# A change to a kernel

A Trainium2 kernel in raw Bass. Each change is traced through the code before it is run; then its result is given, and at the end why.

## The inputs

From the reference program:

~~~python
D_MODEL = 1024
BATCH = 1
SEQ = 256
DEPTH = 1
NORM_EPS = 1e-6
RWKV_HEAD = 64
RWKV_HEADS = D_MODEL // RWKV_HEAD
RWKV_DIM = RWKV_HEADS * RWKV_HEAD
DECAY_LORA = 64
ICLR_LORA = 64
GATE_LORA = 160
GN_EPS = 64e-5
RWKV_SPLIT = (RWKV_DIM, RWKV_DIM, RWKV_DIM, DECAY_LORA, ICLR_LORA, GATE_LORA)
RWKV_COLS = sum(RWKV_SPLIT)
NSA_HEAD = 64
NSA_HEADS = D_MODEL // NSA_HEAD
NSA_GROUPS = 4
NSA_HPG = NSA_HEADS // NSA_GROUPS
NSA_KV = NSA_GROUPS * NSA_HEAD
CMP_BLOCK = 32
CMP_STRIDE = 16
CMP_HIDDEN = 128
SLC_BLOCK = 64
N_SELECT = 16
WINDOW = 512
Q_BLOCK = 128
NSA_SPLIT = (NSA_HEADS * NSA_HEAD,) + (NSA_KV,) * 6 + (3 * NSA_HEADS,)
NSA_COLS = sum(NSA_SPLIT)
GATE_COLS = 2 * D_MODEL
IN_COLS = RWKV_COLS + NSA_COLS + GATE_COLS
D_FF = ((8 * D_MODEL // 3 + 255) // 256) * 256
CONV_W = 3
NEG_INF = -1e30
TINY = 1e-30
FORCE = 1e9
DEPTH_2 = 2
BLOCK = 128
EPS = 1e-6
HEAD_DIM = 64
SB_HEADS = 8
SW_HEADS = 8
SW_KV_HEADS = 2
SW_GROUP = SW_HEADS // SW_KV_HEADS
def setup_inputs(seed=0):
    out = dict(first_inputs(seed))
    for name, value in second_inputs(seed + 1).items():
        if name != "x":
            out[name + "_2"] = value
    return out
def setup_inputs(seed=0):
    import zlib
    import numpy as np
    out = dict(_drawn_inputs(seed))
    spreads = {}
    factors = {'rwkv_ln_b': 3.568,
     'cmp_pos_k': 8.0,
     'ffn_conv_b': 3.046,
     'attn_norm_2': 6.861,
     'ffn_norm_2': 4.414,
     'even_sinks_2': 8.0,
     'mla_q_norm_2': 8.0,
     'mla_kv_norm_2': 8.0,
     'final_norm_2': 2.842}
    for name, (base, spread) in spreads.items():
        noise = np.random.default_rng([zlib.crc32(name.encode()), seed]).standard_normal(out[name].shape)
        drawn = base * np.exp(spread * noise) if base else spread * noise
        out[name] = __import__('jax').numpy.asarray(drawn.astype(out[name].dtype))
    for name, factor in factors.items():
        out[name] = (out[name] * factor).astype(out[name].dtype)
    return out
~~~

## The kernel

This version passes the check below. Parts that the changes do not touch are left out, as marked.

~~~python
from contextlib import ExitStack
import math
import numpy as np
import concourse.bass as bass
from concourse import mybir
F32 = mybir.dt.float32
F32R = mybir.dt.float32r
I32 = mybir.dt.int32
ALU = mybir.AluOpType
ACT = mybir.ActivationFunctionType
AX = mybir.AxisListType.X
P = 128
S = 256
D = 1024
KT = D // P
NB = S // P
HD = 64
H = D // HD
PAIRS = H // 2
CH = 64
NC = S // CH
GROUPS = 4
HPG = H // GROUPS
N_CMP = (S - 32) // 16 + 1
SB_HEADS = 8
SW_HEADS = 8
Q_RANK, KV_RANK, ROPE = 384, 256, 32
F_FF = 2816
FT = F_FF // P
RING = 4
UNIT = 2048
# ... lines 32 to 34 left out
SCALE = HD ** -0.5
# ... lines 36 to 43 left out
U = {}
N_UNITS = 0
for _name, _n in PLAN:
    U[_name] = N_UNITS
# ... lines 48 to 60 left out
N_SMALL = 0
# ... lines 62 to 69 left out
def build(nc, ins, out):
    weights, aux_d, const_d, small_d, rows_d, swbias_d, x_d, pos_d = ins
    with ExitStack() as ctx:
        def sb(name, shape, dt=F32):
            return ctx.enter_context(nc.sbuf_tensor(name, shape, dt))
        def sem(name):
            return ctx.enter_context(nc.semaphore(name))
        ps = [ctx.enter_context(nc.psum_tensor(f"ps{i}", [P, 512], F32)) for i in range(8)]
        ring = sb("ring", [P, RING, UNIT])
        x = sb("x", [P, NB, D])
        xn = sb("xn", [P, NB, D])
        hT = sb("hT", [P, KT, S])
        oT = sb("oT", [P, KT, S])
        cst = sb("cst", [P, N_CONST])
# ... lines 84 to 90 stand in the diff
        sc = sb("sc", [P, 2, KEYS])
        pT = sb("pT", [P, 2, KEYS])
        mx = sb("mx", [P, 2, 8])
# ... lines 94 to 97 left out
        w_hi, w_lo = sb("w_hi", [P, 2, UNIT], F32R), sb("w_lo", [P, 2, UNIT], F32R)
        h_hi, h_lo = sb("h_hi", [P, KT, S], F32R), sb("h_lo", [P, KT, S], F32R)
# ... lines 100 to 113 left out
        def small(name):
            return sml[:, SO[name][0]:SO[name][1]]
        ident = const("ident")
# ... lines 117 to 197 left out
        unit_done = sem("unit_done")
# ... lines 199 to 202 left out
        out_done = sem("out_done")
        phases = {}
        def phase_end(e):
            phases[id(e)] = phases.get(id(e), 0) + 1
            e.drain().then_inc(phase, 1)
            e.wait_ge(phase, 4 * phases[id(e)])
        def arrived(e, u, i=0, step=RING):
            assert step == RING
            e.wait_ge(slot_full[u % RING], 16 * (u // RING + 1) + 16 * i)
        norms = ["mix", "ffn0", "attn1", "ffn1", "attn2", "ffn2"]
        sq_ready = sem("sq_ready")
        root_ready = sem("root_ready")
# ... lines 215 to 220 stand in the diff
        zs_ready, mixed, cum_ready, exp_ready = map(sem, ("zs_ready", "mixed", "cum_ready", "exp_ready"))
        nrm_ready, bkar_ready, gram, p0_ready = map(sem, ("nrm_ready", "bkar_ready", "gram", "p0_ready"))
        shift_ready = sem("shift_ready")
        q0_mm, q0_ready = sem("q0_mm"), sem("q0_ready")
        pow_mm, pq_ready, z_mm, z_ready = map(sem, ("pow_mm", "pq_ready", "z_mm", "z_ready"))
        r_mm, r_ready, u_mm, u_ready = map(sem, ("r_mm", "r_ready", "u_mm", "u_ready"))
        ds_mm, state_ready = sem("ds_mm"), sem("state_ready")
        y_mm, y_ready, mean_mm, yq_ready, var_mm = map(sem, ("y_mm", "y_ready", "mean_mm", "yq_ready", "var_mm"))
        rstd_root, rwkv_tail = sem("rstd_root"), sem("rwkv_tail")
# ... lines 230 to 240 left out
        ga_ready, gb_done, gb_ready, m_ready, sq2_ready, sum_ready, root2_ready, post_done = map(sem, (
            "ga_ready", "gb_done", "gb_ready", "m_ready", "sq2_ready", "sum_ready", "root2_ready", "post_done"))
        ff_copied, ff_conv, ff_tanh, ff_free, ff_act = map(sem, (
            "ff_copied", "ff_conv", "ff_tanh", "ff_free", "ff_act"))
        w_hi_d, w_hi_p, w_lo_d, w_lo_p, h_hi_ready, act_split = map(sem, (
# ... lines 246 to 249 left out
        for name, n in (("ffn0", FU), ("even", 9), ("even_out", 4), ("ffn1", FU), ("mla", 3), ("mla_out", 4),
                        ("ffn2", FU)):
            SPLIT[name] = n_split
            n_split += n
        def in_steps(e, step, tail=None):
            step(0, 0)
            with e.Fori(0, (FT - 2) // 4) as i:
                for j in range(1, 5):
# ... lines 258 to 264 left out
        WH = UNIT // 2
        e_lo, e_hi, v_out = map(sem, ("e_lo", "e_hi", "v_out"))
# ... lines 267 to 269 left out
        apart = sem("apart")
        swb_in, rope_pos, final_ready = map(sem, ("swb_in", "rope_pos", "final_ready"))
# ... lines 272 to 278 left out
        def _(sp):
            sp.dma_start(x[:], x_d).then_inc(params_in, 16)
            sp.dma_start(cst[:], const_d).then_inc(params_in, 16)
            sp.dma_start(sml[:], small_d).then_inc(params_in, 16)
            for u in range(RING):
                sp.dma_start(ring[:, u, :], weights[u]).then_inc(slot_full[u], 16)
            groups = N_UNITS // RING
            with sp.Fori(1, groups) as i:
                for j in range(RING):
                    sp.wait_ge(unit_done, i * RING + (j - RING + 1))
                    sp.dma_start(ring[:, j, :], weights[i * RING + j]).then_inc(slot_full[j], 16)
# ... lines 290 to 295 stand in the diff
                w = ring[:, u % RING, :].rearrange("p (k c) -> p k c", k=KT)
                for k in range(keys):
                    m = pe.matmul(dst, w[:, k, tile * P:tile * P + width], rhs[:, k, :],
# ... lines 299 to 305 left out
            def transposes(src):
                pe.wait_ge(xn_ready, n_norm.setdefault("pe", 0) + 1)
                n_norm["pe"] += 1
                for k in range(KT):
                    for b in range(NB):
                        m = pe.transpose(ps[4 + k // 2][:, (k % 2) * S + b * P:(k % 2) * S + b * P + P],
                                         src[:, b, k * P:(k + 1) * P], ident)
                    if k % 2:
                        m.then_inc(tr_ready, 1)
            def t_rows(u0, lhs, n_units, i=0):
# ... lines 316 to 328 stand in the diff
                        pe.wait_ge(gb_done, n - 1)
                    u = U["gate_b"] + n
                    arrived(pe, u)
# ... lines 332 to 340 left out
            def attention(insts, n0, fill=iter(()), rate=(0, 0)):
                N = len(insts)
                for s in range(N + 2):
# ... lines 344 to 360 left out
                    if s >= 2:
# ... lines 362 to 365 left out
                        pe.matmul(o[:, 0:HD], pT[:, t % 2, 0:P], values(0), start=True, stop=True)
# ... lines 367 to 390 stand in the diff
                    unit(j, FT // 4)
# ... lines 392 to 417 stand in the diff
            pe.wait_ge(params_in, 48)
# ... lines 419 to 637 left out
            for m in range(4):
                if m >= 2:
                    pe.wait_ge(m_ready, m - 1)
# ... lines 641 to 659 stand in the diff
            w = [t[:, 0, :].rearrange("p (k c) -> p k c", k=KT) for t in (w_hi, w_lo)]
            h = (h_hi, h_lo)
            split_product(ps[0][:, 0:S], [([t[:, k, 0:P] for t in w], [t[:, k, :] for t in h]) for k in range(KT)])
            for b in range(NB):
                m = split_product(ps[2][:, b * P:(b + 1) * P],
                                  [([t[:, k, b * P:(b + 1) * P] for t in h], [t[:, k, P:2 * P] for t in w])
                                   for k in range(KT)])
            m.then_inc(unit_done, 1)
            for n in range(2):
                unit_split("even", 7 + n)
                w = [t[:, 1 - n, :].rearrange("p (k c) -> p k c", k=4) for t in (w_hi, w_lo)]
                for b in range(NB):
                    m = split_product(ps[4 + b][:], [([t[:, 4 * n + k, b * P:(b + 1) * P] for t in h],
                                                      [t[:, k, :] for t in w]) for k in range(4)],
                                      first=n == 0, last=n == 1)
# ... lines 675 to 684 left out
                           for h in range(4)], SW0 + 4 * i)
# ... lines 686 to 701 stand in the diff
# ... lines 702 to 748 left out
# ... lines 749 to 760 stand in the diff
                act.drain()
                for b in range(NB):
                    m = act.activation(xn[:, b, :], src[:, b, :], ACT.Square, accum_out=stat[:, b:b + 1])
                m.then_inc(sq_ready, 1)
                act.drain()
                act.activation(stat[:, 2:4], stat[:, 0:2], ACT.Sqrt, bias=stat[:, 7:8],
                               scale=1.0 / D).then_inc(root_ready, 1)
# ... lines 768 to 778 left out
            def take_mixer(n):
                act.wait_ge(unit_done, U["gate_b"] + n + 1)
                dst, f = (gbT, ACT.Tanh) if n < 4 else (mT, ACT.Copy)
                act.activation(dst[:, 2 * (n % 4):2 * (n % 4) + 2, :].rearrange("p a t -> p (a t)"), ps[6 + n % 2][:], f,
                               scale=0.5 if n < 4 else 1.0).then_inc(gb_done, 1)
            def exponentials(N, n0, before=lambda s: None):
                for s in range(N):
                    before(s)
                    act.wait_ge(max_ready, n0 + s + 1)
                    act.activation(sc[:, s % 2, 0:P], sc[:, s % 2, 0:P], ACT.Exp, bias=mx[:, s % 2, 2:3],
                                   accum_out=mx[:, s % 2, 4:5])
                    act.activation(sc[:, s % 2, P:KEYS], sc[:, s % 2, P:KEYS], ACT.Exp, bias=mx[:, s % 2, 3:4],
# ... lines 791 to 802 stand in the diff
                for q in range(4):
                    act.wait_ge(tr_ready, 4 * n + q + 1)
                    for k in (2 * q, 2 * q + 1):
                        m = act.activation(h_hi[:, k, :], ps[4 + q][:, (k % 2) * S:(k % 2 + 1) * S],
                                           ACT.Copy, scale=1.0 if gain is None else gain[:, k:k + 1])
                    m.then_inc(h_hi_ready, 1)
            def split_unit(u0, m, i=0):
                arrived(act, u0 + m, i)
                act.activation(w_hi[:, m % 2, WH:], ring[:, (u0 + m) % RING, WH:],
                               ACT.Copy).then_inc(w_hi_p, 1)
                act.activation(w_hi[:, m % 2, 0:WH], ring[:, (u0 + m) % RING, 0:WH],
                               ACT.Copy).then_inc(w_hi_d, 1)
            def prepare_out(u0):
                split_unit(u0, 0)
                split_unit(u0, 1)
                split_input(None)
# ... lines 819 to 971 left out
            for s in sorted(due):
                if s >= 4 * HPG * 2:
                    for n in due[s]:
# ... lines 975 to 993 stand in the diff
                src = ps[m % 2][0:HD, :].rearrange("p (a t) -> p a t", a=2)
                dst = (qa, qa, ka, ka, qb, qb, kb)[m]
                if m < 6:
                    act.activation(dst[0:HD, 4 * (m % 2):4 * (m % 2) + 4:2, :], src, ACT.Copy,
                                   scale=1.0 if m in (2, 3) else SCALE).then_inc(e_lo, 1)
                else:
                    act.activation(kb[0:HD, 0, :], src[:, 0, :], ACT.Copy).then_inc(e_lo, 1)
# ... lines 1001 to 1019 left out
            def sink_exponentials(n0):
                for s in range(4):
                    act.wait_ge(max_ready, n0 + s + 1)
                    act.activation(sc[:, s % 2, 0:P], sc[:, s % 2, 0:P], ACT.Exp, bias=mx[:, s % 2, 2:3],
                                   accum_out=mx[:, s % 2, 4:5])
                    act.activation(sc[:, s % 2, P:KEYS], sc[:, s % 2, P:KEYS], ACT.Exp, bias=mx[:, s % 2, 3:4],
                                   accum_out=mx[:, s % 2, 5:6])
                    act.activation(mx[:, s % 2, 6:8], mx[:, s % 2, 2:4], ACT.Exp,
                                   bias=sink_st[:, s % 2:s % 2 + 1]).then_inc(p_ready, 1)
            with act.Fori(0, 2) as i:
                sink_exponentials(SW0 + 4 * i)
# ... lines 1031 to 1045 stand in the diff
                    split_unit(U["mla_down"], 2)
                for t in range(2):
# ... lines 1048 to 1050 left out
                    dst = cq[:, k, :] if k < 3 else ckv[:, k - 3, :]
# ... lines 1052 to 1063 left out
            for t in range(8):
                act.wait_ge(m_ev, H + t + 1)
                act.activation(kmT[0:HD, 2 * t, :], ps[t % 2][0:HD, 0:S], ACT.Copy).then_inc(k_lo, 1)
# ... lines 1067 to 1070 left out
            with act.Fori(0, 4) as i:
                exponentials(4, MLA0 + 4 * i)
# ... lines 1073 to 1085 stand in the diff
                n = n_norm.setdefault("dve", 0)
                n_norm["dve"] += 1
                r = n_norm['root'] = n_norm.get('root', 0) + 1
                dve.wait_ge(root_ready, r)
                dve.reciprocal(stat[:, 4:6], stat[:, 2:4])
                dve.drain()
                for b in range(NB):
                    m = dve.tensor_scalar(xn[:, b, :], src[:, b, :], stat[:, 4 + b:5 + b], None, ALU.mult)
                m.then_inc(xn_ready, 1)
# ... lines 1095 to 1104 left out
            def attention(N, n0, finish, sink=None, middle=None):
                for s in range(N + 2):
# ... lines 1107 to 1135 left out
                    if s >= 2:
                        t = s - 2
                        dve.drain()
# ... lines 1139 to 1161 stand in the diff
                    dve.wait_ge(h_hi_ready, 4 * (n - 1) + q + 1)
                    for k in (2 * q, 2 * q + 1):
                        src = ps[4 + q][:, (k % 2) * S:(k % 2 + 1) * S]
                        if gain is None:
                            dve.tensor_tensor(h_lo[:, k, :], src, h_hi[:, k, :].bitcast(F32), ALU.subtract)
                        else:
                            dve.scalar_tensor_tensor(h_lo[:, k, :], src, gain[:, k:k + 1],
                                                     h_hi[:, k, :].bitcast(F32), ALU.mult, ALU.subtract)
            def split_unit(u0, name, m, i=0):
# ... lines 1171 to 1181 stand in the diff
                split_input(None)
            def ffn_units(u0, n_ffn, body, tail=None):
# ... lines 1184 to 1212 left out
            def ffn_act(u0, n_ffn):
                ffn_units(u0, n_ffn, lambda j, i: gated(n_ffn, j, i, ps[j % 4][:, 0:S], ps[j % 4][:, S:2 * S]))
            dve.drain().then_inc(max_ready, HEAD0)
# ... lines 1216 to 1221 stand in the diff
            dve.memset(lz, 0.0)
# ... lines 1223 to 1454 left out
            for m in range(4):
                dve.wait_ge(unit_done, U["branch_b"] + m + 1)
                two = slice(2 * m, 2 * m + 2)
# ... lines 1458 to 1482 stand in the diff
                src = ps[m % 2][HD:P, :].rearrange("p (a t) -> p a t", a=2)
                dst = (qa, qa, ka, ka, qb, qb, kb)[m]
# ... lines 1485 to 1523 left out
            prepare_out(U["even_out"], "even_out")
# ... lines 1525 to 1549 stand in the diff
            dve.drain()
# ... lines 1551 to 1608 left out
            prepare_out(U["mla_out"], "mla_out")
# ... lines 1610 to 1634 stand in the diff
                pool.wait_ge(w_hi_p, SPLIT[name] + 4 * i + m + 1)
                pool.sem_inc(apart, 1)
                pool.tensor_tensor(w_lo[:, m % 2, WH:], ring[:, (u0 + m) % RING, WH:],
                                   w_hi[:, m % 2, WH:].bitcast(F32), ALU.subtract).then_inc(w_lo_p, 1)
            def ffn_units(u0, n_ffn):
                def split_act(j, i):
                    m = 4 * i + j
                    pool.wait_ge(ff_act, 4 + n_ffn * FT + m + 1)
                    pool.sem_inc(apart, 1)
                    pool.tensor_copy(a_hi[:, m, :], act_f[:, j % 2, :])
                    pool.drain()
                    pool.tensor_tensor(a_lo[:, m, :], act_f[:, j % 2, :], a_hi[:, m, :].bitcast(F32),
                                       ALU.subtract).then_inc(act_split, 1)
                if n_ffn == 0:
                    in_steps(pool, lambda j, i: split_unit(u0, f"ffn{n_ffn}", j + 2, i), split_act)
                else:
                    def step(j, i):
                        split_unit(u0, f"ffn{n_ffn}", j + 2, i)
                        split_act(j, i)
# ... lines 1654 to 1659 stand in the diff
            pool.drain().then_inc(act_split, 2)
# ... lines 1661 to 1697 left out
            def stage(N, n0, query, bias):
                for s in range(N):
# ... lines 1700 to 1704 left out
                    pool.sem_inc(apart, 1)
                    bias(s, j).then_inc(b_staged, 1)
# ... lines 1707 to 1710 left out
            pool.dma_start(grow[:], rows_d[0:1, :].broadcast_to((P, D))).then_inc(row_in, 16)
            pool.wait_ge(gb_done, 8)
# ... lines 1713 to 1729 stand in the diff
                for s in range(4):
                    pool.wait_ge(s_mm, SB0 + 4 * i + s - 1)
                    pool.sem_inc(apart, 1)
# ... lines 1733 to 1736 left out
            with pool.Fori(0, 2) as i:
# ... lines 1738 to 1742 left out
                for s in range(4):
                    j = s % 2
                    pool.wait_ge(s_mm, SW0 + 4 * i + s - 1)
                    pool.sem_inc(apart, 1)
                    pool.tensor_copy(q_st[0:HD, j, :], qb[0:HD, 4 * i + s, :]).then_inc(q_staged, 1)
                    pool.wait_ge(p_ready, SW0 + 4 * i + s - 1)
                    pool.sem_inc(apart, 1)
                    bias(s, j).then_inc(b_staged, 1)
# ... lines 1751 to 1763 stand in the diff
# ... lines 1764 to 1768 left out
            with pool.Fori(0, 4) as i:
                for s in range(4):
                    pool.wait_ge(s_mm, MLA0 + 4 * i + s - 1)
                    pool.sem_inc(apart, 1)
                    pool.tensor_copy(q_st[0:HD + ROPE, s % 2, :], qm[0:HD + ROPE, 4 * i + s, :]).then_inc(q_staged, 1)
# ... lines 1774 to 1787 stand in the diff
# ... lines 1788 to 1824 left out
    cols = lambda a: a.reshape(-1, P).T
# ... lines 1826 to 1897 left out
    small = np.zeros((P, N_SMALL), np.float32)
# ... lines 1899 to 1938 left out
~~~

## The check

Each version is built for the chip and then run in the instruction-level simulator with its race detector on. The run must end, and the outputs must be finite and agree with the reference within bounds. A version can fail by a data race, a semaphore race, a deadlock, NaN or inf, wrong values, a read of memory that it has not written, or a refusal by the build. The simulator fills memory that was never written with NaN and refuses most reads of bytes that still belong to an earlier tile.

## Change 1, to the kernel above

~~~diff
--- before.py
+++ after.py
@@ -84,7 +84,7 @@
         sml = sb("sml", [P, N_SMALL])
         grow = sb("grow", [P, D])
         pos_i = sb("pos_i", [P, S], I32)
-        stat = sb("stat", [P, 8])
+        stat = sb("stat", [P, 20])
         gates = sb("gates", [P, NB, 48])
         q_st = sb("q_st", [P, 2, S])
         b_st = sb("b_st", [P, 2, KEYS])
@@ -215,6 +215,9 @@
         xn_ready = sem("xn_ready")
         tr_ready = sem("tr_ready")
         tr_free = sem("tr_free")
+        rows_mm, x_ready, row_sq, row_rstd, post_sq, post_rstd, xn_dve, xn_act, xT_mm, hi_out, lo_out = map(sem, (
+            "rows_mm", "x_ready", "row_sq", "row_rstd", "post_sq", "post_rstd", "xn_dve", "xn_act", "xT_mm",
+            "hi_out", "lo_out"))
         n_norm = {}
         lora_mm, lora_free, staged, pair_done = map(sem, ("lora_mm", "lora_free", "staged", "pair_done"))
         lora_up, lora_out, kk2_ready, knorm = map(sem, ("lora_up", "lora_out", "kk2_ready", "knorm"))
@@ -290,6 +293,10 @@
             for u in range(groups * RING, N_UNITS):
                 sp.wait_ge(unit_done, u - RING + 1)
                 sp.dma_start(ring[:, u % RING, :], weights[u]).then_inc(slot_full[u % RING], 16)
+            for b in range(NB):
+                sp.wait_ge(final_ready, 2 * b + 2)
+                sp.dma_start(out[:, b, :], xn[:, b, :]).then_inc(out_done, 16)
+            sp.wait_ge(out_done, 32)
         @block.tensor
         def _(pe):
             def f_tile(dst, u, tile, rhs, keys=KT, width=P, inc=None, i=0):
@@ -316,13 +323,31 @@
                 for n in range(n_units):
                     arrived(pe, u0 + n)
                     w = ring[:, (u0 + n) % RING, :].rearrange("p (k c) -> p k c", k=2)
-                    for k in range(2):
-                        for b in range(NB):
-                            for hf in range(2):
+                    last = n == n_units - 1
+                    for b in range(NB):
+                        for hf in range(2):
+                            for k in range(2):
                                 m = pe.matmul(ps[4 + 2 * b + hf][:], lhs[:, 2 * n + k, b * P:(b + 1) * P],
                                               w[:, k, hf * 512:(hf + 1) * 512],
-                                              start=n == 0 and k == 0, stop=n == n_units - 1 and k == 1)
-                    m.then_inc(unit_done, 1)
+                                              start=n == 0 and k == 0, stop=last and k == 1)
+                            if last:
+                                m.then_inc(rows_mm, 1)
+                    if last:
+                        pe.drain().then_inc(unit_done, 1)
+                    else:
+                        m.then_inc(unit_done, 1)
+            def normed(r):
+                for b in range(NB):
+                    pe.wait_ge(xn_dve, 3 * r + 2 * b + 1)
+                    if b == 0:
+                        pe.wait_ge(xn_dve, 3 * r + 2)
+                    for k in range(KT):
+                        if b == 1 and k == KT // 2:
+                            pe.wait_ge(xn_act, r + 1)
+                        m = pe.transpose(ps[k // 2][:, (k % 2) * S + b * P:(k % 2) * S + b * P + P],
+                                         xn[:, b, k * P:(k + 1) * P], ident)
+                        if b == 1 and k % 2:
+                            m.then_inc(xT_mm, 1)
             def mixer_dense():
                 for n in range(8):
                     if n >= 2:
@@ -367,24 +392,36 @@
                         pe.matmul(o[:, HD:2 * HD], pT[:, t % 2, P:2 * P], values(0), start=True, stop=False)
                         pe.matmul(o[:, HD:2 * HD], pT[:, t % 2, 2 * P:3 * P], values(1), start=False,
                                   stop=True).then_inc(o_mm, 1)
-            def split_product(dst, pairs, first=True, last=True):
-                terms = [(l[a], r[b]) for a, b in ((0, 0), (0, 1), (1, 0)) for l, r in pairs]
-                for n, (l, r) in enumerate(terms):
-                    m = pe.matmul(dst, l, r, start=first and n == 0, stop=last and n == len(terms) - 1)
+            def split_product(dst, pairs, first=True, last=True, before=None):
+                for n, (l, r) in enumerate(pairs):
+                    for a, b in ((0, 0), (0, 1), (1, 0)):
+                        if before is not None and a == b:
+                            before(n)
+                        m = pe.matmul(dst, l[a], r[b], start=first and n == 0 and a == b,
+                                      stop=last and n == len(pairs) - 1 and a == 1)
                 return m
+            def input_ready(r):
+                def wait(k):
+                    if k % 2 == 0:
+                        pe.wait_ge(lo_out, 4 * r + k // 2 + 1)
+                return wait
             def ffn_up(u0, n_ffn):
                 w = [t[:].rearrange("p s (k c) -> p s k c", k=KT) for t in (w_hi, w_lo)]
                 h = (h_hi, h_lo)
-                def unit(j, i):
+                def unit(j, i, before=None):
                     pe.wait_ge(ff_act if n_ffn else ff_free, 4 + n_ffn * FT + 4 * i + j - 3)
                     pe.wait_ge(w_lo_d, SPLIT[f"ffn{n_ffn}"] + 4 * i + j + 1)
                     pe.wait_ge(w_lo_p, SPLIT[f"ffn{n_ffn}"] + 4 * i + j + 1)
                     for tile in range(2):
                         m = split_product(ps[j][:, tile * S:(tile + 1) * S],
                                           [([t[:, j % 2, k, tile * P:(tile + 1) * P] for t in w],
-                                            [t[:, k, :] for t in h]) for k in range(KT)])
+                                            [t[:, k, :] for t in h]) for k in range(KT)],
+                                          before=before if tile == 0 else None)
                     m.then_inc(unit_done, 1)
-                with pe.Fori(0, FT // 4) as i:
+                unit(0, 0, before=input_ready(2 * n_ffn))
+                for j in range(1, 4):
+                    unit(j, 0)
+                with pe.Fori(1, FT // 4) as i:
                     for j in range(4):
                         unit(j, i)
                 for j in range(FT % 4):
@@ -392,26 +429,33 @@
             def unit_split(name, m):
                 pe.wait_ge(w_lo_d, SPLIT[name] + m + 1)
                 pe.wait_ge(w_lo_p, SPLIT[name] + m + 1)
-            def split_f_unit(bank, name, m):
+            def split_f_unit(bank, name, m, before=None):
                 unit_split(name, m)
                 w = [t[:].rearrange("p s (k c) -> p s k c", k=KT) for t in (w_hi, w_lo)]
                 for tile in range(2):
                     ins = split_product(bank[:, tile * S:(tile + 1) * S],
                                         [([t[:, m % 2, k, tile * P:(tile + 1) * P] for t in w],
-                                          [t[:, k, :] for t in (h_hi, h_lo)]) for k in range(KT)])
+                                          [t[:, k, :] for t in (h_hi, h_lo)]) for k in range(KT)],
+                                        before=before if tile == 0 else None)
                 ins.then_inc(unit_done, 1)
             def split_rows(name, m0, lhs, n_units, before=lambda n: None):
                 w = [t[:].rearrange("p s (k c) -> p s k c", k=2) for t in (w_hi, w_lo)]
                 for n in range(n_units):
                     before(n)
                     unit_split(name, m0 + n)
+                    done = n == n_units - 1
                     for b in range(NB):
                         for hf in range(2):
                             m = split_product(ps[4 + 2 * b + hf][:],
                                               [([t[:, 2 * n + k, b * P:(b + 1) * P] for t in lhs],
                                                 [t[:, n % 2, k, hf * 512:(hf + 1) * 512] for t in w])
-                                               for k in range(2)], first=n == 0, last=n == n_units - 1)
-                    m.then_inc(unit_done, 1)
+                                               for k in range(2)], first=n == 0, last=done)
+                            if done:
+                                m.then_inc(rows_mm, 1)
+                    if done:
+                        pe.drain().then_inc(unit_done, 1)
+                    else:
+                        m.then_inc(unit_done, 1)
             def ffn_down(n_ffn):
                 split_rows(f"ffn{n_ffn}", FT, (a_hi, a_lo), FT // 2,
                            lambda n: pe.wait_ge(act_split, 2 + n_ffn * FT + 2 * n + 2))
@@ -641,19 +685,15 @@
                 f_unit(ps[m % 2], U["branch_b"] + m, oT)
             pe.wait_ge(m_ready, 4)
             t_rows(U["w_out"], mT, 4)
-            phase_end(pe)
-            transposes(xn)
-            phase_end(pe)
+            normed(0)
             ffn_up(U["up0"], 0)
             ffn_down(0)
-            phase_end(pe)
-            transposes(xn)
-            phase_end(pe)
+            normed(1)
             for m in range(6):
                 if m >= 2:
                     pe.wait_ge(e_lo, m - 1)
                     pe.wait_ge(e_hi, m - 1)
-                split_f_unit(ps[m % 2], "even", m)
+                split_f_unit(ps[m % 2], "even", m, input_ready(1) if m == 0 else None)
             pe.wait_ge(e_lo, 5)
             pe.wait_ge(e_hi, 5)
             unit_split("even", 6)
@@ -686,16 +726,12 @@
             transposes(xn)
             phase_end(pe)
             split_rows("even_out", 0, (h_hi, h_lo), 4)
-            phase_end(pe)
-            transposes(xn)
-            phase_end(pe)
+            normed(2)
             ffn_up(U["up1"], 1)
             ffn_down(1)
-            phase_end(pe)
-            transposes(xn)
-            phase_end(pe)
+            normed(3)
             for m in range(3):
-                split_f_unit(ps[m], "mla", m)
+                split_f_unit(ps[m], "mla", m, input_ready(3) if m == 0 else None)
             pe.wait_ge(m_sq, 1)
             for k in range(3):
                 pe.matmul(ps[4][:, 0:S], ones, csq[:, k, :], start=k == 0, stop=k == 2)
@@ -749,12 +785,9 @@
             transposes(xn)
             phase_end(pe)
             split_rows("mla_out", 0, (h_hi, h_lo), 4)
-            phase_end(pe)
-            transposes(xn)
-            phase_end(pe)
+            normed(4)
             ffn_up(U["up2"], 2)
             ffn_down(2)
-            phase_end(pe)
         @block.scalar
         def _(act):
             def square_rows(src):
@@ -791,12 +824,32 @@
                                    accum_out=mx[:, s % 2, 5:6]).then_inc(p_ready, 1)
             def square_post(n_post):
                 for q in range(4):
-                    m = act.activation(xn[:, q // 2, (q % 2) * 512:(q % 2 + 1) * 512], ps[4 + q][:], ACT.Square,
-                                       accum_out=mx[:, 0, q:q + 1])
-                m.then_inc(sq2_ready, 1)
-                act.wait_ge(sum_ready, n_post + 1)
-                act.activation(stat[:, 2:4], stat[:, 0:2], ACT.Sqrt, bias=stat[:, 7:8],
-                               scale=1.0 / D).then_inc(root2_ready, 1)
+                    act.wait_ge(rows_mm, 4 * n_post + q + 1)
+                    act.activation(xn[:, q // 2, (q % 2) * 512:(q % 2 + 1) * 512], ps[4 + q][:], ACT.Square,
+                                   scale=1.0 / 32, accum_out=stat[:, 8 + q:9 + q]).then_inc(post_sq, 1)
+            def square_x(r):
+                for q in range(4):
+                    act.wait_ge(x_ready, 4 * r + q + 1)
+                    act.activation(xn[:, q // 2, (q % 2) * 512:(q % 2 + 1) * 512],
+                                   x[:, q // 2, (q % 2) * 512:(q % 2 + 1) * 512], ACT.Square,
+                                   scale=1.0 / 32, accum_out=stat[:, 12 + q:13 + q]).then_inc(row_sq, 1)
+            def boundary(r, u_next, gain, n_post=None):
+                act.wait_ge(unit_done, u_next - 1)
+                split_unit(u_next, 0)
+                if n_post is not None:
+                    square_post(n_post)
+                square_x(r)
+                act.wait_ge(row_rstd, 2 * r + 2)
+                act.activation(xn[:, 1, 512:D], x[:, 1, 512:D], ACT.Copy,
+                               scale=stat[:, 5:6]).then_inc(xn_act, 1)
+                act.wait_ge(unit_done, u_next)
+                for q in range(4):
+                    act.wait_ge(xT_mm, 4 * r + q + 1)
+                    for k in (2 * q, 2 * q + 1):
+                        m = act.activation(h_hi[:, k, :], ps[q][:, (k % 2) * S:(k % 2 + 1) * S],
+                                           ACT.Copy, scale=gain[:, k:k + 1])
+                    m.then_inc(hi_out, 1)
+                split_unit(u_next, 1)
             def split_input(gain):
                 n = n_norm.setdefault("act", 0)
                 n_norm["act"] += 1
@@ -975,19 +1028,10 @@
                         take_mixer(n)
             evacuate_even(oT, None)
             phase_end(act)
-            act.wait_ge(unit_done, U["w_out"] + 4)
-            square_post(0)
-            phase_end(act)
-            square_rows(x)
-            split_input(small("g_ffn"))
-            phase_end(act)
+            act.wait_ge(m_ready, 4)
+            boundary(0, U["up0"], small("g_ffn"), n_post=0)
             ffn_conv(U["up0"])
-            act.wait_ge(unit_done, U["down0"] + FT // 2)
-            square_post(1)
-            phase_end(act)
-            square_rows(x)
-            split_input(small("g_attn2")[:, 0:KT])
-            phase_end(act)
+            boundary(1, U["even_f"], small("g_attn2")[:, 0:KT], n_post=1)
             for m in range(7):
                 act.wait_ge(unit_done, U["even_f"] + m + 1)
                 split_unit(U["even_f"], m + 2)
@@ -1031,15 +1075,9 @@
             prepare_out(U["even_out"])
             phase_end(act)
             rest_of(U["even_out"], 4)
-            phase_end(act)
-            square_rows(x)
-            split_input(small("g_ffn2")[:, 0:KT])
-            phase_end(act)
+            boundary(2, U["up1"], small("g_ffn2")[:, 0:KT])
             ffn_tanh(U["up1"], 1)
-            phase_end(act)
-            square_rows(x)
-            split_input(small("g_attn2")[:, KT:2 * KT])
-            phase_end(act)
+            boundary(3, U["mla_down"], small("g_attn2")[:, KT:2 * KT])
             for m in range(3):
                 act.wait_ge(unit_done, U["mla_down"] + m + 1)
                 if m == 0:
@@ -1073,13 +1111,9 @@
             prepare_out(U["mla_out"])
             phase_end(act)
             rest_of(U["mla_out"], 4)
-            phase_end(act)
-            square_rows(x)
-            split_input(small("g_ffn2")[:, KT:2 * KT])
-            phase_end(act)
+            boundary(4, U["up2"], small("g_ffn2")[:, KT:2 * KT])
             ffn_tanh(U["up2"], 2)
-            phase_end(act)
-            square_rows(x)
+            square_x(5)
         @block.vector
         def _(dve):
             def normalise(src):
@@ -1139,23 +1173,40 @@
                         dve.wait_ge(o_mm, n0 + t + 1)
                         finish(t, ps[4 + t % 2])
                 dve.drain()
-            def post_norm(n_post, n_sq):
-                dve.wait_ge(sq2_ready, n_post + 1)
-                dve.tensor_tensor(stat[:, 0:2], mx[:, 0, 0:4:2], mx[:, 0, 1:4:2], ALU.add).then_inc(sum_ready, 1)
-                dve.wait_ge(root2_ready, n_post + 1)
-                dve.reciprocal(stat[:, 4:6], stat[:, 2:4])
+            def post_norm(n_post):
                 dve.wait_ge(row_in, 16 * (n_post + 1))
-                dve.drain()
+                for b in range(NB):
+                    dve.wait_ge(post_rstd, 2 * n_post + b + 1)
+                    for q in (2 * b, 2 * b + 1):
+                        cols = slice((q % 2) * 512, (q % 2 + 1) * 512)
+                        dve.scalar_tensor_tensor(xn[:, b, cols], ps[4 + q][:], stat[:, 2 + b:3 + b],
+                                                 grow[:, cols], ALU.mult, ALU.mult)
+                    for q in (2 * b, 2 * b + 1):
+                        cols = slice((q % 2) * 512, (q % 2 + 1) * 512)
+                        dve.drain()
+                        dve.tensor_tensor(x[:, b, cols], x[:, b, cols], xn[:, b, cols], ALU.add).then_inc(x_ready, 1)
+            def add_rows(r):
                 for q in range(4):
                     cols = slice((q % 2) * 512, (q % 2 + 1) * 512)
-                    dve.scalar_tensor_tensor(xn[:, q // 2, cols], ps[4 + q][:], stat[:, 4 + q // 2:5 + q // 2],
-                                             grow[:, cols], ALU.mult, ALU.mult)
-                dve.drain()
-                dve.tensor_tensor(x[:], x[:], xn[:], ALU.add)
-            def add_rows():
+                    dve.wait_ge(rows_mm, 4 * r + q + 1)
+                    dve.tensor_tensor(x[:, q // 2, cols], ps[4 + q][:], x[:, q // 2, cols],
+                                      ALU.add).then_inc(x_ready, 1)
+            def boundary(r, u_next, name, gain):
+                dve.wait_ge(row_rstd, 2 * r + 1)
+                for hf in range(2):
+                    dve.tensor_scalar(xn[:, 0, hf * 512:(hf + 1) * 512], x[:, 0, hf * 512:(hf + 1) * 512],
+                                      stat[:, 4:5], None, ALU.mult).then_inc(xn_dve, 1)
+                dve.wait_ge(row_rstd, 2 * r + 2)
+                dve.tensor_scalar(xn[:, 1, 0:512], x[:, 1, 0:512], stat[:, 5:6], None, ALU.mult).then_inc(xn_dve, 1)
+                split_unit(u_next, name, 0)
                 for q in range(4):
-                    cols = slice((q % 2) * 512, (q % 2 + 1) * 512)
-                    dve.tensor_tensor(x[:, q // 2, cols], ps[4 + q][:], x[:, q // 2, cols], ALU.add)
+                    dve.wait_ge(hi_out, 4 * r + q + 1)
+                    for k in (2 * q, 2 * q + 1):
+                        m = dve.scalar_tensor_tensor(h_lo[:, k, :], ps[q][:, (k % 2) * S:(k % 2 + 1) * S],
+                                                     gain[:, k:k + 1], h_hi[:, k, :].bitcast(F32),
+                                                     ALU.mult, ALU.subtract)
+                    m.then_inc(lo_out, 1)
+                split_unit(u_next, name, 1)
             def split_input(gain):
                 n = n_norm["dve_split"] = n_norm.get("dve_split", 0) + 1
                 for q in range(4):
@@ -1171,11 +1222,6 @@
                 dve.wait_ge(w_hi_d, SPLIT[name] + 4 * i + m + 1)
                 dve.tensor_tensor(w_lo[:, m % 2, 0:WH], ring[:, (u0 + m) % RING, 0:WH],
                                   w_hi[:, m % 2, 0:WH].bitcast(F32), ALU.subtract).then_inc(w_lo_d, 1)
-            def first_units(u0):
-                for m in range(2):
-                    arrived(dve, u0 + m)
-                    dve.tensor_copy(w_hi[:, m, WH:], ring[:, (u0 + m) % RING, WH:]).then_inc(w_hi_p, 1)
-                    dve.tensor_copy(w_hi[:, m, 0:WH], ring[:, (u0 + m) % RING, 0:WH]).then_inc(w_hi_d, 1)
             def prepare_out(u0, name):
                 split_unit(u0, name, 0)
                 split_unit(u0, name, 1)
@@ -1216,6 +1262,7 @@
             dve.drain().then_inc(pt_ready, HEAD0)
             dve.drain().then_inc(ff_act, 4)
             dve.memset(stat[:, 6:7], 64e-5)
+            dve.memset(stat[:, 16:18], -0.5)
             dve.memset(stat[:, 7:8], 1e-6).then_inc(eps_ready, 1)
             dve.drain().then_inc(pair_done, 1)
             dve.drain().then_inc(mixed, 1)
@@ -1458,25 +1505,13 @@
                 dve.tensor_tensor(gbT[:, two, :], ps[m % 2][:].rearrange("p (a t) -> p a t", a=2), gbT[:, two, :], ALU.mult)
                 dve.drain()
                 dve.tensor_tensor(mT[:, two, :], mT[:, two, :], gbT[:, two, :], ALU.add).then_inc(m_ready, 1)
-            post_norm(0, 0)
-            phase_end(dve)
             for b in range(2):
                 dve.memset(uz[b], 0.0)
-            first_units(U["up0"])
-            normalise(x)
-            split_unit(U["up0"], "ffn0", 0)
-            split_unit(U["up0"], "ffn0", 1)
-            split_input(small("g_ffn"))
-            phase_end(dve)
+            post_norm(0)
+            boundary(0, U["up0"], "ffn0", small("g_ffn"))
             ffn_conv(U["up0"])
-            post_norm(1, 1)
-            phase_end(dve)
-            first_units(U["even_f"])
-            normalise(x)
-            split_unit(U["even_f"], "even", 0)
-            split_unit(U["even_f"], "even", 1)
-            split_input(small("g_attn2")[:, 0:KT])
-            phase_end(dve)
+            post_norm(1)
+            boundary(1, U["even_f"], "even", small("g_attn2")[:, 0:KT])
             for m in range(7):
                 split_unit(U["even_f"], "even", m + 2)
                 dve.wait_ge(unit_done, U["even_f"] + m + 1)
@@ -1525,25 +1560,11 @@
             phase_end(dve)
             for m in (2, 3):
                 split_unit(U["even_out"], "even_out", m)
-            dve.wait_ge(unit_done, U["even_out"] + 4)
-            add_rows()
-            phase_end(dve)
-            first_units(U["up1"])
-            normalise(x)
-            split_unit(U["up1"], "ffn1", 0)
-            split_unit(U["up1"], "ffn1", 1)
-            split_input(small("g_ffn2")[:, 0:KT])
-            phase_end(dve)
+            add_rows(2)
+            boundary(2, U["up1"], "ffn1", small("g_ffn2")[:, 0:KT])
             ffn_act(U["up1"], 1)
-            dve.wait_ge(unit_done, U["down1"] + FT // 2)
-            add_rows()
-            phase_end(dve)
-            first_units(U["mla_down"])
-            normalise(x)
-            split_unit(U["mla_down"], "mla", 0)
-            split_unit(U["mla_down"], "mla", 1)
-            split_input(small("g_attn2")[:, KT:2 * KT])
-            phase_end(dve)
+            add_rows(3)
+            boundary(3, U["mla_down"], "mla", small("g_attn2")[:, KT:2 * KT])
             rope = const("rope")
             dve.wait_ge(rope_pos, 16)
             dve.tensor_copy(posf, pos_i[:])
@@ -1610,25 +1631,17 @@
             phase_end(dve)
             for m in (2, 3):
                 split_unit(U["mla_out"], "mla_out", m)
-            dve.wait_ge(unit_done, U["mla_out"] + 4)
-            add_rows()
-            phase_end(dve)
-            first_units(U["up2"])
-            normalise(x)
-            split_unit(U["up2"], "ffn2", 0)
-            split_unit(U["up2"], "ffn2", 1)
-            split_input(small("g_ffn2")[:, KT:2 * KT])
-            phase_end(dve)
+            add_rows(4)
+            boundary(4, U["up2"], "ffn2", small("g_ffn2")[:, KT:2 * KT])
             ffn_act(U["up2"], 2)
-            dve.wait_ge(unit_done, U["down2"] + FT // 2)
-            add_rows()
-            phase_end(dve)
-            normalise(x)
+            add_rows(5)
             dve.wait_ge(row_in, 48)
-            dve.drain()
             for b in range(NB):
-                m = dve.tensor_tensor(xn[:, b, :], xn[:, b, :], grow[:], ALU.mult)
-            m.then_inc(final_ready, 1)
+                dve.wait_ge(row_rstd, 10 + b + 1)
+                for hf in range(2):
+                    cols = slice(hf * 512, (hf + 1) * 512)
+                    dve.scalar_tensor_tensor(xn[:, b, cols], x[:, b, cols], stat[:, 4 + b:5 + b], grow[:, cols],
+                                             ALU.mult, ALU.mult).then_inc(final_ready, 1)
         @block.gpsimd
         def _(pool):
             def split_unit(u0, name, m, i=0):
@@ -1654,6 +1667,24 @@
                     in_steps(pool, step)
                 for m in range(FT, FU - 2):
                     split_unit(u0, f"ffn{n_ffn}", m + 2)
+            def root_post(n_post):
+                for b in range(NB):
+                    pool.wait_ge(post_sq, 4 * n_post + 2 * b + 2)
+                    pool.sem_inc(apart, 1)
+                    pool.tensor_scalar(stat[:, 2 + b:3 + b], stat[:, 8 + 2 * b:9 + 2 * b],
+                                       stat[:, 9 + 2 * b:10 + 2 * b], 1e-6, ALU.add, ALU.add)
+                    pool.drain()
+                    pool.tensor_tensor(stat[:, 2 + b:3 + b], stat[:, 2 + b:3 + b], stat[:, 16:17],
+                                       ALU.pow).then_inc(post_rstd, 1)
+            def root_x(r):
+                for b in range(NB):
+                    pool.wait_ge(row_sq, 4 * r + 2 * b + 2)
+                    pool.sem_inc(apart, 1)
+                    pool.tensor_scalar(stat[:, 4 + b:5 + b], stat[:, 12 + 2 * b:13 + 2 * b],
+                                       stat[:, 13 + 2 * b:14 + 2 * b], 1e-6, ALU.add, ALU.add)
+                    pool.drain()
+                    pool.tensor_tensor(stat[:, 4 + b:5 + b], stat[:, 4 + b:5 + b], stat[:, 16:17],
+                                       ALU.pow).then_inc(row_rstd, 1)
             def split_units(u0, name, *units):
                 for m in units:
                     split_unit(u0, name, m)
@@ -1713,17 +1744,19 @@
             for k in range(KT):
                 m = pool.tensor_scalar(gbT[:, k, :], gbT[:, k, :], 0.5, 0.5, ALU.mult, ALU.add)
             m.then_inc(gb_ready, 1)
-            phase_end(pool)
-            split_units(U["up0"], "ffn0", 0, 1)
+            split_units(U["up0"], "ffn0", 0)
+            root_post(0)
+            root_x(0)
+            split_units(U["up0"], "ffn0", 1)
             pool.dma_start(grow[:], rows_d[1:2, :].broadcast_to((P, D))).then_inc(row_in, 16)
-            phase_end(pool)
             ffn_units(U["up0"], 0)
-            phase_end(pool)
-            split_units(U["even_f"], "even", 0, 1)
+            split_units(U["even_f"], "even", 0)
+            root_post(1)
+            root_x(1)
+            split_units(U["even_f"], "even", 1)
             pool.dma_start(grow[:], rows_d[2:3, :].broadcast_to((P, D))).then_inc(row_in, 16)
             pool.dma_start(pos_i[:], pos_d.broadcast_to((P, S))).then_inc(rope_pos, 16)
             pool.dma_start(swb, swbias_d).then_inc(swb_in, 16)
-            phase_end(pool)
             split_units(U["even_f"], "even", *range(2, 9))
             phase_end(pool)
             with pool.Fori(0, 2) as i:
@@ -1751,13 +1784,13 @@
             split_units(U["even_out"], "even_out", 0, 1)
             phase_end(pool)
             split_units(U["even_out"], "even_out", 2, 3)
-            phase_end(pool)
-            split_units(U["up1"], "ffn1", 0, 1)
-            phase_end(pool)
+            split_units(U["up1"], "ffn1", 0)
+            root_x(2)
+            split_units(U["up1"], "ffn1", 1)
             ffn_units(U["up1"], 1)
-            phase_end(pool)
-            split_units(U["mla_down"], "mla", 0, 1)
-            phase_end(pool)
+            split_units(U["mla_down"], "mla", 0)
+            root_x(3)
+            split_units(U["mla_down"], "mla", 1)
             split_units(U["mla_down"], "mla", 2)
             pool.wait_ge(kr_ready, 1)
             for h in range(H):
@@ -1774,14 +1807,11 @@
             split_units(U["mla_out"], "mla_out", 0, 1)
             phase_end(pool)
             split_units(U["mla_out"], "mla_out", 2, 3)
-            phase_end(pool)
-            split_units(U["up2"], "ffn2", 0, 1)
-            phase_end(pool)
+            split_units(U["up2"], "ffn2", 0)
+            root_x(4)
+            split_units(U["up2"], "ffn2", 1)
             ffn_units(U["up2"], 2)
-            phase_end(pool)
-            pool.wait_ge(final_ready, 1)
-            pool.dma_start(out, xn[:]).then_inc(out_done, 16)
-            pool.wait_ge(out_done, 16)
+            root_x(5)
 def _tiles(w, c0, c1):
     return w[:, c0:c1].reshape(w.shape[0] // P, P, c1 - c0).transpose(1, 0, 2)
 def _constants():
~~~

### Trace

**Step 1. Hunks in order.**
- `stat` grows from 8 to 20 columns, 48 bytes per partition more.
- Eleven semaphores are added.
- SP takes over the output store, one DMA per `b`, waiting on `final_ready`.
- `t_rows` and `split_rows` increment `rows_mm` for each finished bank 4 to 7, and raise `unit_done` by a drain on the last unit.
- `normed(r)` transposes `xn` into banks 0 to 3 and increments `xT_mm`.
- `split_product` changes its term order. `input_ready` waits on `lo_out`.
- On PE, phases between layers go and `normed` replaces `transposes`.
- On ACT, `square_post` and `square_x` work by quarter, and `boundary` splits two units, squares rows, scales a quarter of `xn` and fills `h_hi`.
- On DVE, `post_norm`, `add_rows` and `boundary` work by quarter. `first_units` goes. The `uz` memset moves up.
- On Pool, `root_post` and `root_x` compute the reciprocal roots by `ALU.pow`. `split_units` 0 and 1 are separated.

**Step 2. Output store.** `final_ready` gets two increments per `b`. SP waits 2, then 4, so both halves of row block `b` have landed. `out_done` then reaches 32 from two DMAs on one semaphore, and only the full 32 is awaited. This closes.

**Step 3. `rows_mm` counts.** Each products block gives 4: w_out 4, down0 8, even_out 12, down1 16, mla_out 20, down2 24. `square_post(1)` waits 5 to 8, `add_rows(2)` waits 9 to 12, and `add_rows(5)` waits 21 to 24. In `t_rows`, k is now innermost, with `start=n == 0 and k == 0` once per bank. The four groups are in four banks, so no `first_mm` clears another group.

**Step 4. Term order.** For a pair n the order is (0,0), (0,1), (1,0). `a == b` holds only for (0,0), so start is set once, at n = 0. Stop comes at the last (1,0). Correct.

**Step 5. `xn` between engines, r = 0.** ACT writes its squares into `xn[:, 0]` and reaches `post_sq` 2. Pool writes `stat[2]`, giving `post_rstd` 1. DVE overwrites `xn[:, 0]`, drains, adds and gives `x_ready` 1 and 2. `square_x` rewrites the same quarters only after that. `row_sq` 2 leads to `row_rstd` 1, and DVE then writes `xn[:, 0]`. ACT's quarter follows `row_rstd` 2, which follows its own `row_sq` 4. Every overwrite is ordered.

**Step 6. `normed`.** `xn_dve` gets 3 per boundary. For r = 1 the waits are 4, 5 and 6, matching the halves of `b` = 0 and the first half of `b` = 1. `xn_act` r+1 covers the fourth quarter at k = 4. ACT and DVE read bank q after `xT_mm` 4r+q+1, when the transposes into that bank are finished, since matmuls complete in order. DVE reads it after `hi_out`. PE rewrites bank 0 after `lo_out` 4r+1, at k = 0, and reaches bank 1 only after the k = 6 wait. No bank collision appears.

**Step 7. Operands.** The pointer scalars in `root_x` are fp32 `[P, 1]` in SBUF on Pool. `stat[:, 16:18]` is set to -0.5 by DVE in its opening block, before the `eps_ready` memset, and Pool passes phases before the first root. The Trainium skill does not say whether Pool takes `pow` in a tensor_tensor. The scale 1/32 squared is 1/1024 = 1/D, so the sums are means.

**Step 8. `uz` memset.** It formerly followed a phase. Where `uz` lies is left out, so nothing is decided from it.

**Step 9. `h_hi` in `boundary`.** For r = 2, `split_rows` for even_out reads `(h_hi, h_lo)`. ACT waits for `unit_done` ≥ `u_next` before writing `h_hi`, and the last unit's increment is on the drain. Closed.

**Step 10. `w_hi` slot 0 in `boundary`.** The lines are `act.wait_ge(unit_done, u_next - 1)` followed by `split_unit(u_next, 0)`, which writes `w_hi[:, 0, WH:]` and then `w_hi[:, 0, 0:WH]`. The wait leaves the last unit of the previous layer possibly running. Does that unit read slot 1?
- r = 2 and r = 4: the previous block has 4 units, n = 0 to 3. The last reads `t[:, n % 2]` = slot 1, so slot 0 is free once n = 2 is done. Good.
- r = 0: w_out reads `ring` and `mT`, not `w_hi`. Good as far as printed.
- r = 1: the previous block is `ffn_down(0)`, called with `FT // 2` units. FT = 2816/128 = 22, so n = 0 to 10. The last, n = 10, reads `t[:, n % 2, ...]` = slot 0 of `w_hi` and `w_lo`.

**Step 11. Is the parity shifted somewhere?** Unit m = FT + n = 32 is split into `w_hi[:, m % 2]` = slot 0, the same slot PE uses. The removed wait on this side was `U["down0"] + FT // 2`, meaning 11 finished down units. After `ffn_down(0)` PE's next units are the even units, and `unit_done` counts one per unit, so `U["even_f"]` = `U["down0"]` + 11. The new wait is therefore for `U["down0"]` + 10, which is met by the last matmul of n = 9.

**Step 12. Does anything else hold ACT?** `arrived` for `even_f` needs the DMA into its ring slot. SP issues that after unit `even_f` - 4 is done, at `unit_done` `even_f` - 3, earlier than the wait at issue. `square_post` and its `rows_mm` waits stand after the split, not before. The phase that once separated them is removed. PE at n = 10 waits for `act_split`, `w_lo_d` and `w_lo_p` 33, all earlier events, and then runs 4 banks × 6 matmuls of 512 columns that read `w_hi[:, 0]`. ACT is released at exactly the start of that stretch. No path orders those reads before ACT's write.

**Step 13. Followers.** Pool's `split_units(U["even_f"], "even", 0)` waits only for `w_hi_p` 34, from this same ACT copy, and overwrites `w_lo[:, 0, WH:]`, which n = 10 also reads. DVE's half comes later, after `row_rstd`, which follows `rows_mm`. The same parity recurs at r = 3 after down1.

**Step 14. Weighing.** Counts, banks and `xn` ownership hold up. The early split of unit 0 suits a four-unit predecessor but not an eleven-unit one. At boundary 1 ACT writes `w_hi[:, 0]` and PE reads it without an ordering edge, on every schedule. The values would probably suffer too, but the race detector should meet the unordered access first. The unseen `pow` legality and the `uz` placement are lesser risks. The forecast is a data race on `w_hi` at the end of the first FFN.

Verdict before the run: it fails with a data race (chance of passing: 4 in 100).

### Result

The version failed with a data race.

~~~text
RaceCondition: Single-core race (core 0)
WRITE(w_hi) without proper synchronization with prior op READ(w_hi) which is Pool instruction #229, but this WRITE is only synchronized with Pool instructions through #228.
Prior Instruction I-10555 :  PL TensorTensor out=[dt.float32r@w_lo_set+1024:[[4096, 128], [1, 1024]]] in=[dt.float32@ring_set+3072:[[8192, 128], [1, 1024]], dt.float32@w_hi_set+1024:[[4096, 128], [1, 1024]]] op=AluOpType.subtract  update:S[w_lo_p]++1
Current Instruction I-6823 : ACT Activation wait:S[slot_full2]>=320 out=[dt.float32r@w_hi_set+1024:[[4096, 128], [1, 1024]]] in=[dt.float32@ring_set+5120:[[8192, 128], [1, 1024]], 0, 1, 0] func=ActivationFunctionType.Copy  update:S[w_hi_p]++1
~~~

## Trying a fix

Steps 10 to 13 found this. `slot_full2>=320` with `ring_set+5120` is ACT's copy of unit 78, `U["even_f"]`; Pool's #229 reads slot 0 for unit 77, m = 32. Boundaries 1 and 3 need `unit_done` at `u_next`; four-unit predecessors may keep `u_next - 1`.

~~~diff
--- before.py
+++ after.py
@@ -835,5 +835,5 @@
                                    scale=1.0 / 32, accum_out=stat[:, 12 + q:13 + q]).then_inc(row_sq, 1)
             def boundary(r, u_next, gain, n_post=None):
-                act.wait_ge(unit_done, u_next - 1)
+                act.wait_ge(unit_done, u_next - 1 + r % 2)
                 split_unit(u_next, 0)
                 if n_post is not None:
~~~

At r = 1 and 3 ACT now copies only after PE's last down unit, which itself waited for both `w_lo` halves, so Pool's and DVE's reads and PE's reads all precede the write. DVE's and Pool's `w_lo` overwrites inherit the order. PE's drain needs nothing from ACT's boundary, so no deadlock. Counts stay. The run never reached the later boundaries; aliases in left-out lines could still hide a second fault. Chance of passing: 80 in 100.

The patched version passed the check.

The passing run confirms that the wait with `r % 2` removes the reported race and lets all later boundaries pass; the patched version was not run on a chip. The patch cures the fault. It gives up the overlap of the first `w_hi` copy with the last down unit at boundaries 1 and 3, and keeps it at 0, 2 and 4. Boundary 3 had the same slip and is mended by the same line; no run tested it alone.

## Why change 1 failed

A write by one engine needs synchronization with another engine's earlier reads of the same bytes. That rule is the message's. The Trainium skill's overview says that engines run in parallel and synchronize only through semaphores.

Before the change, `first_units` ran after a phase that PE, Pool and ACT had joined, and ACT had waited for `U["down0"] + FT // 2`. Without that order a chip could give PE or Pool the wrong weights (not run).

The trace in hindsight. The forecast of the trace was right. Steps 10 and 11 decided it: 11 down units put the last one in slot 0, while the wait covers only ten.

Step 12 is false where it calls `w_lo_p` 33 among "all earlier events". PE needs 33 before n = 10, but ACT's wait proves only 32. The same holds for `w_lo_d` 33 on the printed lines: DVE's read of `w_hi[:, 0, 0:WH]` is not ordered before ACT's second write either. Pool's read behind the 33rd is the reported access; the trace named PE's reads and, in step 13, the later `w_lo` write. For the same reason "ACT is released at exactly the start of that stretch" is wrong: release comes when n = 9 ends, and n = 10 may still be waiting. Step 12 also miscounts the reads: of the 4 × 6 matmuls only 16 read `w_hi[:, 0]`, since in the term (0,1) of each pair the weights come from `w_lo`.

The second site, r = 3, is closed in the patched version by the same line. Its pass settles, for the check only, the doubts on `pow` and on `uz`, where the lines that place `uz` were left out.

To carry over. When a phase barrier gives way to a wait that leaves the preceding unit running, compute which half that last unit uses from its real index, for each predecessor length. Check every engine that reads that half, including the one preparing the low part.
